# A change to a kernel

A Trainium2 kernel in Tile. Each change is traced through the code before it is run; then its result is given, and at the end why.

## The inputs

From the reference program:

~~~python
D_MODEL = 2048
BATCH = 1
SEQ = 256
DEPTH = 1
DEC_BATCH = 8
DEC_SEQ = 8
PAST_LEN = 2048
PAGE_SIZE = 128
RET_WIDTH = D_MODEL // 2
SGU_WIDTH = D_MODEL - RET_WIDTH
RET_HEADS = 8
RET_DK = RET_WIDTH // RET_HEADS
RET_DV = RET_WIDTH // RET_HEADS
SGU_GROUPS = 8
SGU_CH = SGU_WIDTH // SGU_GROUPS
CHUNK = 128
D_FF = 4 * D_MODEL
IN_WIDTH = 4 * RET_WIDTH + 2 * SGU_WIDTH
ROPE_THETA = 10000.0
EPS = 1e-6
kernel_name = "hybrid_retention_sgu_decoder_step"
_drawn_inputs = setup_inputs
def setup_inputs(seed: int = 0) -> dict:
    key = jax.random.key(seed)
    ks = jax.random.split(key, 24)
    f32 = jnp.float32
    nrm = lambda k, shape, s: jax.random.normal(k, shape, f32) * s
    return {
        "x_prompt": nrm(ks[0], (BATCH, SEQ, D_MODEL), 1.0),
        "x_sample": nrm(ks[1], (DEC_BATCH, DEC_SEQ, D_MODEL), 1.0),
        "state_ret": nrm(ks[2], (DEPTH, DEC_BATCH, RET_HEADS, RET_DK, RET_DV), 0.1),
        "c_prompt": nrm(ks[3], (BATCH, D_MODEL), 1.0),
        "c_sample": nrm(ks[4], (DEC_BATCH, D_MODEL), 1.0),
        "w_ada": nrm(ks[5], (DEPTH, D_MODEL, 6 * D_MODEL), D_MODEL ** -0.5),
        "b_ada": nrm(ks[6], (DEPTH, 6 * D_MODEL), 0.02),
        "g_pre_mix": 1.0 + nrm(ks[7], (DEPTH, D_MODEL), 0.02),
        "g_post_mix": 1.0 + nrm(ks[8], (DEPTH, D_MODEL), 0.02),
        "g_pre_ffn": 1.0 + nrm(ks[9], (DEPTH, D_MODEL), 0.02),
        "g_post_ffn": 1.0 + nrm(ks[10], (DEPTH, D_MODEL), 0.02),
        "w_in": nrm(ks[11], (DEPTH, D_MODEL, IN_WIDTH), D_MODEL ** -0.5),
        "w_s": nrm(ks[12], (DEPTH, SGU_GROUPS, CHUNK, CHUNK), 0.5 * CHUNK ** -0.5),
        "b_s": 1.0 + nrm(ks[13], (DEPTH, SGU_GROUPS, CHUNK), 0.02),
        "ln_g": 1.0 + nrm(ks[14], (DEPTH, SGU_WIDTH), 0.02),
        "ln_b": nrm(ks[15], (DEPTH, SGU_WIDTH), 0.02),
        "w_o": nrm(ks[16], (DEPTH, RET_WIDTH + SGU_WIDTH, D_MODEL), (RET_WIDTH + SGU_WIDTH) ** -0.5),
        "w_ff1": nrm(ks[17], (DEPTH, D_MODEL, D_FF), D_MODEL ** -0.5),
        "w_ff2": nrm(ks[18], (DEPTH, D_FF, D_MODEL), D_FF ** -0.5),
    }
def setup_inputs(seed=0):
    import zlib
    import numpy as np
    out = dict(_drawn_inputs(seed))
    spreads = {}
    factors = {'g_post_mix': 15.0,
     'g_pre_ffn': 54.34,
     'g_post_ffn': 81.103,
     'b_s': 61.833,
     'ln_g': 24.243,
     'ln_b': 23.996}
    for name, (base, spread) in spreads.items():
        noise = np.random.default_rng([zlib.crc32(name.encode()), seed]).standard_normal(out[name].shape)
        drawn = base * np.exp(spread * noise) if base else spread * noise
        out[name] = __import__('jax').numpy.asarray(drawn.astype(out[name].dtype))
    for name, factor in factors.items():
        out[name] = (out[name] * factor).astype(out[name].dtype)
    return out
~~~

## The kernel

This version passes the check below.

~~~python
from contextlib import ExitStack
import numpy as np
import concourse.bass as bass
from concourse import mybir
from concourse._compat import with_exitstack
F32 = mybir.dt.float32
F32R = mybir.dt.float32r
AF = mybir.ActivationFunctionType
ALU = mybir.AluOpType
P = 128
D = 2048
KB = D // P
TP = 256
NB = 8
NS = 8
TS = NB * NS
T = TP + TS
H = 8
DK = 128
PAST = 2048
FF = 4 * D
NC_FF = 4
EPS = 1e-6
NSLOT = 104
NRAW = 4
NHALF = 3
EXTRA_LAST = 16
EXTRA_G = 1
EXTRA_O = 1
GATE_AT = 17
WL_POOL = 3
NPOOL = 4
NY_G = 4
CHUNKS = [1, 1, 2, 4, 8]
N_ORDER = [40 + i for i in range(8)]
for _h in range(8):
    N_ORDER += [_h, 8 + _h, 16 + _h]
U_ORDER = [32 + i for i in range(8)]
U_EARLY = True
if U_EARLY:
    N_ORDER += U_ORDER
    G_ORDER = [24 + i for i in range(8)]
else:
    G_ORDER = U_ORDER + [24 + i for i in range(8)]
ZT = len(N_ORDER)
def _per_piece(ci):
    return 8 if ci == 0 else 16 // CHUNKS[ci]
def _w_in_pieces():
    out, k0 = [], 0
    for ci, kc in enumerate(CHUNKS):
        nt = _per_piece(ci)
        for q in range(0, ZT, nt):
            out.append((list(range(k0, k0 + kc)), N_ORDER[q : q + nt]))
        k0 += kc
    return out + [(list(range(KB)), [t]) for t in G_ORDER]
def _ada_groups():
    pre, k0 = [], 0
    for kc in CHUNKS:
        if kc == 1:
            pre.append([KB + k0, k0])
        else:
            pre += [[KB + k, KB + k + 1, k, k + 1] for k in range(k0, k0 + kc, 2)]
        k0 += kc
    gt1 = [[2 * KB + 4 * q + j for j in range(4)] for q in range(4)]
    ffn = [[4 * KB + k, 4 * KB + k + 1, 3 * KB + k, 3 * KB + k + 1] for k in range(0, KB, 2)]
    gt2 = [[5 * KB + 4 * q + j for j in range(4)] for q in range(4)]
    return pre, gt1, ffn, gt2
@with_exitstack
def hybrid_step(ctx: ExitStack, tc, A, O):
    nc = tc.nc
    slots = ctx.enter_context(tc.tile_pool(name="slots", bufs=NSLOT))
    wp = ctx.enter_context(tc.tile_pool(name="wp", bufs=2))
    cp = ctx.enter_context(tc.tile_pool(name="cp", bufs=1))
    tp = ctx.enter_context(tc.tile_pool(name="tp", bufs=4))
    ps_acc = ctx.enter_context(tc.tile_pool(name="ps_acc", bufs=4, space=bass.MemoryType.PSUM))
    ps_ada = ctx.enter_context(tc.tile_pool(name="ps_ada", bufs=1, space=bass.MemoryType.PSUM))
    ps_sm = ctx.enter_context(tc.tile_pool(name="ps_sm", bufs=3, space=bass.MemoryType.PSUM))
    uid = [0]
    def nm(s):
        uid[0] += 1
        return f"{s}_{uid[0]}"
    def slot(s="z", dt=F32, shape=(P, T)):
        return slots.tile(list(shape), dt, tag="slot", name=nm(s))
    def small(s="sm"):
        return ps_sm.tile([P, 512], F32, tag="sm", name=nm(s))
    V, S, G, PE = nc.vector, nc.scalar, nc.gpsimd, nc.tensor
    def tt(out, a, b, op, eng=None):
        (eng or V).tensor_tensor(out=out, in0=a, in1=b, op=op)
    def sam(t):
        return t[:, TP:T].rearrange("p (b s) -> p b s", b=NB)
    def smod(m, f):
        return m[:, f, 1:9].unsqueeze(2).broadcast_to([P, NB, NS])
    eps = cp.tile([P, 1], F32, name="eps")
    V.memset(eps, EPS)
    cT = cp.tile([P, KB, 9], F32, name="cT")
    S.dma_start(cT, A["c"])
    csil = cp.tile([P, KB, 32], F32, name="csil")
    V.memset(csil, 0.0)
    S.activation(csil[:, :, 0:9], cT, AF.Silu)
    warm = cp.tile([P, 1], F32, name="warm")
    S.activation(warm, csil[:, 0, 0:1], AF.Abs_reciprocal_sqrt, bias=eps)
    vec = cp.tile([P, 160], F32, name="vec")
    S.dma_start(vec, A["vec"])
    cst = cp.tile([P, A["cst"].shape[1]], F32, name="cst")
    S.dma_start(cst, A["cst"])
    ident = cst[:, 0:128]
    ones = cst[:, 128:256]
    sel = cst[:, 384:416]
    sdec = cst[:, 272:288]
    crs = cst[:, 288:352].rearrange("p (h s) -> p h s", h=H)
    bm = cst[:, 352:384].rearrange("p (q b) -> p q b", q=4)
    bada = vec[:, 0:96]
    gvec = [vec[:, 96 + 16 * i : 112 + 16 * i] for i in range(4)]
    b1 = cp.tile([P, 96], F32, name="b1")
    V.tensor_scalar_add(b1, bada, 1.0)
    A1, SH1, G1, A2, SH2, G2 = [
        cp.tile([P, KB, 9], F32, name=n) for n in ("A1", "SH1", "G1", "A2", "SH2", "G2")
    ]
    mods = [SH1, A1, G1, SH2, A2, G2]
    def rsqrt_(out, var, n):
        y, a = [slot("rq") if n == T else tp.tile([P, n], F32, tag=f"rq{n}", name=nm("rq")) for _ in range(2)]
        S.activation(y, var, AF.Abs_reciprocal_sqrt, bias=eps)
        V.scalar_tensor_tensor(out=a, in0=y, scalar=-0.5, in1=y, op0=ALU.mult, op1=ALU.mult)
        V.scalar_tensor_tensor(out=a, in0=var, scalar=EPS, in1=a, op0=ALU.add, op1=ALU.mult)
        V.scalar_tensor_tensor(out=out, in0=a, scalar=1.5, in1=y, op0=ALU.add, op1=ALU.mult)
    def mean_part(pm, q, first, last):
        PE.matmul(pm[:, :T], ones, q, start=first, stop=last)
    def mean_rsqrt(parts, pm=None):
        if pm is None:
            pm = small("pm")
            for i, q in enumerate(parts):
                mean_part(pm, q, i == 0, i == len(parts) - 1)
        r = slot("r")
        rsqrt_(r, pm[:, :T], T)
        return r
    ada_piece = [0]
    def ada_group(feats):
        ncol = P * len(feats)
        nk = 2048 // ncol
        acc = None
        for pc in range(KB // nk):
            w = wp.tile([P, 2048], F32, tag="raw", bufs=NRAW, name=nm("adaw"))
            nc.sync.dma_start(w, A["w_ada"][ada_piece[0]])
            ada_piece[0] += 1
            if acc is None:
                acc = ps_ada.tile([P, 512], F32, tag="ada", name=nm("ada"))
            for k in range(nk):
                kb = pc * nk + k
                j = kb % 4
                PE.matmul(
                    acc[32 * j : 32 * j + 32, :ncol],
                    csil[:, kb, :],
                    w[:, k * ncol : (k + 1) * ncol],
                    start=kb < 4,
                    stop=kb >= KB - 4,
                    tile_position=(0, 32 * j),
                )
            if pc == KB // nk - 1:
                nf = len(feats)
                part = wp.tile([P, 512], F32, tag="part", name=nm("part"))
                V.transpose(part[:, :ncol], acc[:, :ncol])
                pv = part[:, :ncol].rearrange("p (i q r) -> p i q r", i=nf, q=4)
                pt = small("adaT")
                for q in range(4):
                    PE.matmul(pt[32 * q : 32 * q + 32, : 9 * nf], sel, pv[:, :, q, 0:9], start=True, stop=True, tile_position=(0, 32 * q))
                for i, f in enumerate(feats):
                    six, kb = f // KB, f % KB
                    src = pt[:, 9 * i : 9 * i + 9]
                    dst = mods[six][:, kb, :]
                    if six in (0, 3):
                        V.tensor_scalar(dst, src, bada[:, f : f + 1], None, op0=ALU.add)
                    else:
                        sc = (b1 if six in (1, 4) else bada)[:, f : f + 1]
                        gi = {1: 0, 2: 1, 4: 2, 5: 3}[six]
                        V.tensor_scalar(dst, src, sc, gvec[gi][:, kb : kb + 1], op0=ALU.add, op1=ALU.mult)
            yield
    def ada_seq(groups):
        for g in groups:
            yield from ada_group(g)
    def steps(it, n):
        for _ in range(n):
            next(it, None)
    def load_w(src, ncol=KB, eng=None):
        w = wp.tile([P, 2048], F32, tag="raw", bufs=NRAW, name=nm("raw"))
        nc.sync.dma_start(w[:, : P * ncol], src)
        blocks = []
        for c0 in range(0, ncol, 8):
            n = P * min(8, ncol - c0)
            wh = wp.tile([P, 1024], F32R, tag="wh", bufs=NHALF, name=nm("wh"))
            wl = wp.tile([P, 1024], F32R, tag="wl", bufs=NHALF, name=nm("wl"))
            r = w[:, P * c0 : P * c0 + n]
            S.copy(wh[:, :n], r)
            tt(wl[:, :n], r, wh[:, :n].bitcast(F32), ALU.subtract, eng)
            for i in range(0, n, P):
                blocks.append((wh[:, i : i + P], wl[:, i : i + P]))
        return blocks
    def mm3(acc, w, a, start, stop):
        wh, wl = w
        ah, al = a
        PE.matmul(acc[:, :T], wh, ah, start=start, stop=False)
        PE.matmul(acc[:, :T], wh, al, start=False, stop=False)
        PE.matmul(acc[:, :T], wl, ah, start=False, stop=stop)
    def new_acc():
        return ps_acc.tile([P, 512], F32, tag="acc", name=nm("acc"))
    def split(src, eng=None):
        hi, lo = slot("hi", F32R), slot("lo", F32R)
        S.copy(hi, src)
        tt(lo, src, hi.bitcast(F32), ALU.subtract, eng)
        return hi, lo
    def modulate(xt, r, Am, Sm, f, eng=None):
        t = slot("mt")
        V.scalar_tensor_tensor(out=t[:, :TP], in0=xt[:, :TP], scalar=Am[:, f, 0:1], in1=r[:, :TP], op0=ALU.mult, op1=ALU.mult)
        eng = eng or G
        tt(t[:, TP:], xt[:, TP:], r[:, TP:], ALU.mult, eng)
        tt(sam(t), sam(t), smod(Am, f), ALU.mult, eng)
        tt(sam(t), sam(t), smod(Sm, f), ALU.add, eng)
        hi, lo = slot("hi", F32R), slot("lo", F32R)
        S.activation(hi[:, :TP], t[:, :TP], AF.Identity, bias=Sm[:, f, 0:1])
        S.copy(hi[:, TP:], t[:, TP:])
        hb = hi.bitcast(F32)
        V.scalar_tensor_tensor(out=lo[:, :TP], in0=t[:, :TP], scalar=Sm[:, f, 0:1], in1=hb[:, :TP], op0=ALU.add, op1=ALU.subtract)
        tt(lo[:, TP:], t[:, TP:], hb[:, TP:], ALU.subtract)
        return hi, lo
    k0s = [sum(CHUNKS[:i]) for i in range(len(CHUNKS))]
    g_pre, g_gt1, g_ffn, g_gt2 = _ada_groups()
    ada_a, ada_b = ada_seq(g_pre), ada_seq(g_gt1 + g_ffn)
    ada_c = ada_seq(g_gt2)
    x = [slot("x") for _ in range(KB)]
    for i in range(KB):
        (G if i % 3 == 2 else nc.sync).dma_start(x[i], A["x"][i])
    sqx = []
    for i in range(KB):
        sq = slot("sq")
        if i % 2 == 0:
            S.activation(sq, x[i], AF.Square)
            sqx.append(sq)
        else:
            tt(sq, x[i], x[i], ALU.mult)
            tt(sqx[-1], sqx[-1], sq, ALU.add)
            if i % 4 == 3:
                tt(sqx[-2], sqx[-2], sqx[-1], ALU.add)
                sqx.pop()
    r1 = mean_rsqrt(sqx)
    steps(ada_a, 2 * CHUNKS[0])
    gateT = [None] * 8
    rope = {}
    sg = {}
    def sgu_loads():
        def ld(n, cols, src, rows=P):
            t = slot(n)
            nc.sync.dma_start(t[:rows, :cols], src)
            return t
        sg["lng"] = [ld("lng", 256, A["ln_g"][j].partition_broadcast(P)) for j in range(4)]
        sg["lnb"] = [ld("lnb", 256, A["ln_b"][j].partition_broadcast(P)) for j in range(4)]
        sg["tri"] = ld("tri", 192, A["tri"])
        sg["ws"] = [ld("ws", 256, A["w_s"][j]) for j in range(4)]
        sg["wss"] = [ld("wss", 256, A["w_ss"][j], TS) for j in range(2)]
        sg["bs"] = [ld("bs", 256, A["b_s"][j].partition_broadcast(P)) for j in range(4)]
        for n in ("cos", "sin"):
            rope[n] = ld(n, T, A[n])
    def sgu(vs):
        lng, lnb, tri = sg["lng"], sg["lnb"], sg["tri"]
        for j in range(4):
            w = sg["ws"][j][:, :256].rearrange("p (g t) -> p g t", g=2)
            tt(w, w, tri[:, :P].unsqueeze(1).broadcast_to([P, 2, P]), ALU.mult, G)
        for j in range(2):
            w = sg["wss"][j][:TS, :256].rearrange("p (g t) -> p g t", g=4)
            tt(w, w, tri[:TS, P : P + TS].unsqueeze(1).broadcast_to([TS, 4, TS]), ALU.mult, G)
        for j in range(8):
            S.activation(vs[j], vs[j], AF.Gelu_apprx_tanh)
        rows = [P, P, TS]
        gv = [[slot("gv") for _ in range(4)] for _ in range(3)]
        st = [tp.tile([P, 4, 6], F32, tag="st", name=nm("st")) for _ in range(3)]
        mv = cp.tile([P, 3, 2], F32, name="sgu_mv")
        V.memset(mv, 1.0)
        rs = cp.tile([P, 3], F32, name="sgu_rs")
        for t in range(3):
            n = rows[t]
            for j in range(4):
                pt = small("gvT")
                for e in range(2):
                    PE.transpose(pt[:n, P * e : P * (e + 1)], vs[2 * j + e][:, P * t : P * t + n], ident)
                S.copy(gv[t][j][:n, :256], pt[:n, :256])
                V.bn_stats(st[t][:n, j, :], gv[t][j][:n, :256])
            V.bn_aggr(mv[:n, t, :], st[t][:n])
        rsqrt_(rs, mv[:, :, 1], 3)
        for t in (2, 0, 1):
            n = rows[t]
            for j in range(4):
                g = gv[t][j][:n, :256]
                V.tensor_scalar(g, g, mv[:n, t, 0:1], rs[:n, t : t + 1], op0=ALU.subtract, op1=ALU.mult)
                tt(g, g, lng[j][:n, :256], ALU.mult, G)
                tt(g, g, lnb[j][:n, :256], ALU.add, G)
                if t == 2:
                    nc.sync.dma_start(O["v"][j], g)
        sg["gv"] = gv
    def sgu_gate():
        gv = sg.pop("gv")
        for j in range(4):
            ws, wss, bs = sg["ws"][j], sg["wss"][j // 2], sg["bs"][j]
            for e in range(2):
                pg = small("gate")
                cs = slice(P * e, P * (e + 1))
                for t in range(2):
                    PE.matmul(pg[:, P * t : P * (t + 1)], gv[t][j][:, cs], ws[:, cs], start=True, stop=True)
                PE.matmul(pg[:, TP:T], gv[2][j][:TS, cs], wss[:TS, TS * (2 * (j % 2) + e) : TS * (2 * (j % 2) + e + 1)], start=True, stop=True)
                gt = slot("gate")
                tt(gt[:, :TP].rearrange("p (c t) -> p c t", c=2), pg[:, :TP].rearrange("p (c t) -> p c t", c=2),
                   bs[:, cs].unsqueeze(1).broadcast_to([P, 2, P]), ALU.add)
                tt(sam(gt), pg[:, TP:T].rearrange("p (b s) -> p b s", b=NB),
                   bs[:, P * e : P * e + NS].unsqueeze(1).broadcast_to([P, NB, NS]), ALU.add)
                gateT[2 * j + e] = gt
    def rot(q):
        sw = slot("sw")
        S.copy(sw[0:64, :], q[64:128, :])
        S.copy(sw[64:128, :], q[0:64, :])
        tt(q, q, rope["cos"], ALU.mult)
        tt(sw, sw, rope["sin"], ALU.mult)
        tt(q, q, sw, ALU.add)
    oT = [None] * 8
    q_pad = [cp.tile([P, 272], F32, name=f"q_pad{i}") for i in range(2)]
    s_pad = [cp.tile([P, P], F32, name=f"s_pad{i}") for i in range(2)]
    for t in q_pad + s_pad:
        G.memset(t, 0.0)
    def ijs(a):
        return a.rearrange("p (i j s) -> p i j s", i=2, j=4)
    def rows_ijs(a):
        return a.rearrange("p (j c) -> p j c", j=4)[:, :, 0:16].rearrange("p j (i s) -> p i j s", i=2)
    def ret_pair(qkv, pr, o, mv):
        kts, vts = slot("kts"), slot("vts")
        os_ = slot("os")
        s0s, qs = [], []
        for e in range(2):
            h = 2 * pr + e
            q, k, v = qkv[e]
            rot(q)
            rot(k)
            s0 = [slot("s0") for _ in range(4)]
            for i in range(4):
                nc.sync.dma_start(s0[i][:, :256], A["s0"][h, i])
            dm = slot("dm")
            nc.sync.dma_start(dm, A["dmask"][h])
            rw = slice(64 * e, 64 * e + 64)
            c0 = TP if e == 0 else TP - 64
            nr = 64 if e == 0 else 128
            pv = small("pv")
            for t in range(2):
                PE.transpose(pv[:, P * t : P * (t + 1)], v[:, P * t : P * (t + 1)], ident)
            PE.transpose(pv[:nr, 256:384], v[:, c0:T], ident)
            vt = slot("vt")
            V.tensor_copy(vt[:, :256], pv[:, :256])
            V.tensor_copy(vts[rw, :128], pv[rw, 256:384])
            pk = small("pk")
            for t in range(2):
                PE.transpose(pk[:, P * t : P * (t + 1)], k[:, P * t : P * (t + 1)], ident)
            PE.transpose(pk[:nr, 256:384], k[:, c0:T], ident)
            kt = slot("kt")
            for t in range(2):
                S.activation(kt[:, P * t : P * (t + 1)], pk[:, P * t : P * (t + 1)], AF.Copy, scale=sdec[:, 2 * h + t : 2 * h + t + 1])
            S.copy(kts[rw, :128], pk[rw, 256:384])
            sc = small("sc")
            PE.matmul(sc[:, 0:256], k[:, 0:128], q[:, 0:256], start=True, stop=True)
            PE.matmul(sc[:, 256:384], k[:, 128:256], q[:, 128:256], start=True, stop=True)
            PE.matmul(sc[:nr, 384:448], k[:, c0:T], q[:, TP:T], start=True, stop=True)
            sT, sT1, sp = slot("sT"), slot("sT1"), s_pad[pr % 2]
            tt(sT[:, :256], sc[:, :256], dm[:, :256], ALU.mult)
            tt(sT1[:, :128], sc[:, 256:384], dm[:, :128], ALU.mult)
            tt(rows_ijs(sp[rw, :]), ijs(sc[rw, 384:448]), ijs(dm[rw, TP:T]), ALU.mult)
            qp = q_pad[e]
            tt(qp[:].rearrange("p (i r) -> p i r", i=2)[:, :, 0:128].rearrange("p i (j c) -> p i j c", j=4)[:, :, :, 0:8],
               ijs(q[:, TP:T]), crs[:, h, :].unsqueeze(1).unsqueeze(1).broadcast_to([P, 2, 4, NS]), ALU.mult)
            po = small("po")
            PE.matmul(po[:, 0:128], sT[:, 0:128], vt[:, 0:128], start=True, stop=True)
            PE.matmul(po[:, 128:256], sT[:, 128:256], vt[:, 0:128], start=True, stop=False)
            PE.matmul(po[:, 128:256], sT1[:, 0:128], vt[:, 128:256], start=False, stop=True)
            PE.matmul(po[:, 256:384], sp[rw, :], vts[rw, :128], start=True, stop=False)
            for i in range(2):
                for j in range(4):
                    b = 4 * i + j
                    PE.matmul(po[32 * j : 32 * j + 32, 256:384], qp[:, 128 * i + 32 * j : 128 * i + 32 * j + 32],
                              s0[b // 2][:, P * (b % 2) : P * (b % 2) + P], start=False, stop=i == 1, tile_position=(0, 32 * j))
            later.append((h, kt, vt))
            o[h] = slot("o")
            S.copy(o[h][:, :256], po[:, :256])
            S.copy(os_[:, P * e : P * (e + 1)], po[:, 256:384])
            s6 = tp.tile([P, 3, 6], F32, tag="st6", name=nm("st6"))
            m_ = mv[:, h % 4]
            for t in range(2):
                V.bn_stats(s6[:, t, :], o[h][:, P * t : P * (t + 1)])
                V.bn_aggr(m_[:, t, :], s6[:, t, :])
            V.bn_stats(s6[:, 2, :], os_[:, P * e : P * (e + 1)])
            V.bn_aggr(m_[:, 2, :], s6[:, 2, :])
            s0s.append(s0)
        for i in range(4):
            ve = slot("ve")
            tt(ve[:, :256].rearrange("p (b e) -> p b e", b=2), vts[:, :128].unsqueeze(1).broadcast_to([P, 2, P]),
               bm[:, pr, 2 * i : 2 * i + 2].unsqueeze(2).broadcast_to([P, 2, P]), ALU.mult, G)
            pns = [small("pn") for _ in range(2)]
            for e in range(2):
                rw = slice(64 * e, 64 * e + 64)
                PE.matmul(pns[e][:, :256], kts[rw, :128], ve[rw, :256], start=True, stop=True)
            for e in range(2):
                h = 2 * pr + e
                g8 = float((1.0 - 2.0 ** (-5.0 - h)) ** NS)
                sb = s0s[e][i][:, :256]
                V.scalar_tensor_tensor(out=sb, in0=sb, scalar=g8, in1=pns[e][:, :256], op0=ALU.mult, op1=ALU.add)
                nc.sync.dma_start(O["ss"][h, i], sb)
        return os_
    later = []
    def prompt_state():
        h, kt, vt = later.pop(0)
        pp = small("pp")
        for t in range(2):
            PE.matmul(pp[:, :P], kt[:, P * t : P * (t + 1)], vt[:, P * t : P * (t + 1)], start=t == 0, stop=t == 1)
        st = slot("stp")
        S.copy(st[:, :P], pp[:, :P])
        nc.sync.dma_start(O["sp"][h], st[:, :P])
    def ret_norm(hs, o, oss, mv):
        rs = tp.tile([P, 12], F32, tag="rs12", name=nm("rs12"))
        rsqrt_(rs, mv[:].rearrange("p h t c -> p (h t) c")[:, :, 1], 12)
        for h in hs:
            os_ = oss[(h % 4) // 2]
            pt = small("oT")
            for t in range(3):
                src = o[h][:, P * t : P * (t + 1)] if t < 2 else os_[:, P * (h % 2) : P * (h % 2) + P]
                i = 3 * (h % 4) + t
                V.tensor_scalar(src, src, mv[:, h % 4, t, 0:1], rs[:, i : i + 1], op0=ALU.subtract, op1=ALU.mult)
                PE.transpose(pt[:, P * t : P * (t + 1)], src, ident)
            ot = slot("oT")
            S.copy(ot[:, :TP], pt[:, :TP])
            V.tensor_copy(ijs(ot[:, TP:]), rows_ijs(pt[:, 256:384]))
            oT[h] = ot
    z = {}
    hx = []
    pend = {"o": {}, "oss": [], "mv": None}
    mix = [None] * KB
    def mix_u(j, src):
        a = slot("act")
        S.activation(a, src, AF.Gelu_apprx_tanh)
        tt(a, a, gateT[j], ALU.mult)
        mix[8 + j] = split(a)
    def mix_g(j, src):
        a = slot("act")
        S.activation(a, src, AF.Silu)
        tt(a, a, oT[j], ALU.mult)
        mix[j] = split(a)
    def after_tile(ti):
        if ti == 7:
            sgu([z.pop(t) for t in N_ORDER[:8]])
        elif ti == GATE_AT:
            sgu_gate()
        elif ti >= 32:
            mix_u(ti - 32, z.pop(N_ORDER[ti]))
        elif ti > 7 and (ti - 8) % 6 == 5:
            pr = (ti - 8) // 6
            qkv = [[z.pop(c * 8 + 2 * pr + e) for c in range(3)] for e in range(2)]
            if pr % 2 == 0:
                pend["o"], pend["oss"] = {}, []
                pend["mv"] = tp.tile([P, 4, 3, 2], F32, tag="mv", bufs=2, name=nm("mv"))
            pend["oss"].append(ret_pair(qkv, pr, pend["o"], pend["mv"]))
            if pr % 2 == 1:
                ret_norm([2 * pr - 2, 2 * pr - 1, 2 * pr, 2 * pr + 1], pend["o"], pend["oss"], pend["mv"])
    pieces = _w_in_pieces()
    offs = [0]
    for ks, ts_ in pieces:
        offs.append(offs[-1] + P * P * len(ks) * len(ts_))
    def w_in_piece(i):
        ks, ts_ = pieces[i]
        n = len(ks) * len(ts_)
        return load_w(A["w_in"][offs[i] : offs[i + 1]].rearrange("(p c) -> p c", p=P), n, G if i < WL_POOL else V)
    piece = 0
    for ci, kc in enumerate(CHUNKS):
        k0 = k0s[ci]
        last = ci == len(CHUNKS) - 1
        for k in range(k0, k0 + kc):
            hx.append(modulate(x[k], r1, A1, SH1, k, V if ci == 0 else G))
        if last:
            sgu_loads()
        nt = _per_piece(ci)
        npc = -(-ZT // nt)
        extra = 2 * CHUNKS[ci + 1] if not last else EXTRA_LAST
        done = 0
        for g in range(npc):
            w = w_in_piece(piece)
            piece += 1
            want = extra * (g + 1) // npc
            steps(ada_b if last else ada_a, want - done)
            done = want
            for t in range(min(nt, ZT - g * nt)):
                ti = g * nt + t
                f = N_ORDER[ti]
                acc = new_acc()
                for k in range(kc):
                    mm3(acc, w[t * kc + k], hx[k0 + k], k == 0, k == kc - 1)
                if ci == 0:
                    z[f] = slot("z")
                    if ti % 3 == 2:
                        V.tensor_copy(z[f], acc[:, :T])
                    else:
                        S.copy(z[f], acc[:, :T])
                elif kc == 1 and ti % 2 == 0:
                    tmp = slot("zt")
                    S.copy(tmp, acc[:, :T])
                    tt(z[f], z[f], tmp, ALU.add, G)
                else:
                    tt(z[f], z[f], acc[:, :T], ALU.add)
                if last:
                    after_tile(ti)
    for gi, f in enumerate(G_ORDER):
        w = w_in_piece(piece)
        piece += 1
        steps(ada_b, EXTRA_G)
        acc = new_acc()
        for k in range(KB):
            mm3(acc, w[k], hx[k], k == 0, k == KB - 1)
        (mix_u if f >= 32 else mix_g)(f % 8, acc[:, :T])
    def project(name, base, n, act, order, first4, extra, done, w0=None):
        m = 0
        while m < n:
            if m == 0 and first4:
                accs = [new_acc() for _ in range(4)]
                for pc in range(4):
                    w = w0 if w0 and pc == 0 else load_w(A[name][base + pc])
                    extra()
                    for kk in range(4):
                        k = order[4 * pc + kk]
                        for i in range(4):
                            mm3(accs[i], w[4 * kk + i], act[k], pc == 0 and kk == 0, pc == 3 and kk == 3)
                for i in range(4):
                    done(i, accs[i])
                m = 4
                continue
            w = load_w(A[name][base + m])
            extra()
            acc = new_acc()
            for i in range(KB):
                k = order[i]
                mm3(acc, w[k], act[k], i == 0, i == KB - 1)
            done(m, acc)
            m += 1
    xs = [None] * KB
    gm = [None] * KB
    sums = {}
    def add_sq(key, src, final):
        sq = slot("sq")
        S.activation(sq, src, AF.Square)
        if key not in sums:
            sums[key] = [sq]
        elif final:
            sums[key].append(sq)
        else:
            tt(sums[key][0], sums[key][0], sq, ALU.add, G)
    def scale_by(src, Gm, f):
        t = slot("gm")
        V.tensor_scalar(t[:, :TP], src[:, :TP], Gm[:, f, 0:1], None, op0=ALU.mult)
        tt(sam(t), src[:, TP:T].rearrange("p (b s) -> p b s", b=NB), smod(Gm, f), ALU.mult)
        return t
    def done_o(m, acc):
        add_sq("m", acc[:, :T], m == KB - 1)
        gm[m] = scale_by(acc, G1, m)
        xs[m] = slot("x")
        nc.sync.dma_start(xs[m], A["x"][m])
    ks_o = list(range(8, 16)) + list(range(8))
    nat = list(range(KB))
    project("w_o", 0, KB, mix, ks_o, True, lambda: steps(ada_b, EXTRA_O), done_o)
    w0 = load_w(A["w_ff1"][0])
    rm = mean_rsqrt(sums["m"])
    x1 = xs
    pm1 = small("pm")
    for f in list(range(KB - NPOOL, KB)) + list(range(KB - NPOOL)):
        e = V if f < KB - NPOOL else G
        tt(gm[f], gm[f], rm, ALU.mult, e)
        tt(xs[f], xs[f], gm[f], ALU.add, e)
        if e is G:
            tt(gm[f], x1[f], x1[f], ALU.mult, G)
        else:
            S.activation(gm[f], x1[f], AF.Square)
            if f % 4 == 3:
                steps(ada_b, 1)
            if f % 3 == 2:
                for _ in range(2):
                    prompt_state()
    while later:
        prompt_state()
    for f in range(KB):
        mean_part(pm1, gm[f], f == 0, f == KB - 1)
    r2 = mean_rsqrt(None, pm1)
    steps(ada_b, 100)
    h2 = [modulate(x1[f], r2, A2, SH2, f) for f in range(KB)]
    facc = [None] * KB
    for c in range(NC_FF):
        act = [None] * KB
        def done_1(m, acc):
            rl, a = slot("rl"), slot("a")
            S.activation(rl, acc[:, :T], AF.Relu)
            tt(a, rl, rl, ALU.mult, G)
            act[m] = split(a)
        project("w_ff1", 16 * c, KB, h2, nat, c == 0, lambda: steps(ada_c, 1) if c < 2 else None, done_1, w0 if c == 0 else None)
        def done_2(m, acc):
            if c == 0:
                facc[m] = slot("f")
                S.copy(facc[m], acc[:, :T])
                return
            tt(facc[m], facc[m], acc[:, :T], ALU.add)
            if c == NC_FF - 1:
                add_sq("f", facc[m], m == KB - 1)
                facc[m] = scale_by(facc[m], G2, m)
        project("w_ff2", 16 * c, KB, act, nat, False, lambda: None, done_2)
    rf = mean_rsqrt(sums["f"])
    for f in list(range(KB - NY_G, KB)) + list(range(KB - NY_G)):
        e = G if f >= KB - NY_G else V
        tt(facc[f], facc[f], rf, ALU.mult, e)
        tt(facc[f], facc[f], x1[f], ALU.add, e)
        (S if f % 2 else nc.sync).dma_start(O["y"][f], facc[f])
def _consts():
    f4 = np.float32
    inv = f4(1.0) / (10000.0 ** (np.arange(0, DK, 2) / DK)).astype(f4)
    pos = np.concatenate([np.arange(TP), np.tile(PAST + np.arange(NS), NB)]).astype(f4)
    ang = (inv[:, None] * pos[None, :]).astype(f4)
    cos = np.concatenate([np.cos(ang)] * 2, 0).astype(f4)
    sin = np.concatenate([-np.sin(ang), np.sin(ang)], 0).astype(f4)
    gam = 1.0 - 2.0 ** (-5.0 - np.arange(H, dtype=np.float64))
    sc = DK ** -0.5
    dm = np.zeros((H, P, T))
    m, n = np.arange(P)[:, None], np.arange(TP)[None, :]
    sb, ss = np.divmod(np.arange(TS), NS)
    same = (sb[:, None] == sb[None, :]) & (ss[None, :] >= ss[:, None])
    for h in range(H):
        dm[h, :, :TP] = np.where(n >= m, gam[h] ** np.maximum(n - m, 0), 0.0) * sc
        blk = np.where(same, gam[h] ** np.maximum(ss[None, :] - ss[:, None], 0), 0.0) * sc
        dm[h, :TS, TP:] = blk
        dm[h, TS:, TP:] = blk
    cst = np.zeros((P, 416))
    cst[:, 0:128] = np.eye(P)
    cst[:, 128:256] = 1.0 / D
    cst[:, 384:416] = np.tile(np.eye(32), (4, 1))
    for h in range(H):
        for t in range(2):
            cst[:, 272 + 2 * h + t] = gam[h] ** (TP - 1 - (P * t + np.arange(P))) * sc
        cst[:, 288 + 8 * h : 296 + 8 * h] = gam[h] ** (np.arange(NS) + 1.0)
    for pr in range(4):
        for b in range(NB):
            for e in range(2):
                col = np.where(sb == b, gam[2 * pr + e] ** (NS - 1.0 - ss), 0.0) * sc
                cst[64 * e : 64 * e + 64, 352 + 8 * pr + b] = col
    tri = np.zeros((P, 192))
    tri[:, :P] = np.arange(P)[None, :] >= np.arange(P)[:, None]
    tri[:TS, P:] = same
    return {"cos": cos, "sin": sin, "dmask": dm.astype(f4), "cst": cst.astype(f4), "tri": tri.astype(f4)}
def _layout(i):
    g = {k: np.asarray(v) for k, v in i.items()}
    f = np.ascontiguousarray
    r = _consts()
    x = np.concatenate([g["x_prompt"].reshape(TP, D), g["x_sample"].reshape(TS, D)], 0)
    r["x"] = f(x.T).reshape(KB, P, T)
    c = np.concatenate([g["c_prompt"].reshape(1, D), g["c_sample"].reshape(NB, D)], 0)
    r["c"] = f(c.T.reshape(KB, P, 9).transpose(1, 0, 2))
    vecs = [g["b_ada"], g["g_pre_mix"], g["g_post_mix"], g["g_pre_ffn"], g["g_post_ffn"]]
    r["vec"] = f(np.concatenate([v.reshape(-1, P) for v in vecs], 0).T)
    r["ln_g"] = f(g["ln_g"].reshape(4, 256))
    r["ln_b"] = f(g["ln_b"].reshape(4, 256))
    ws = g["w_s"][0]
    r["w_s"] = f(ws.transpose(2, 0, 1).reshape(P, 4, 256).transpose(1, 0, 2))
    wss = np.tile(ws[:, :NS, :NS].transpose(2, 0, 1), (NB, 1, NB))
    r["w_ss"] = f(wss.reshape(TS, 2, 256).transpose(1, 0, 2))
    r["b_s"] = f(g["b_s"].reshape(4, 256))
    s0 = g["state_ret"][0].reshape(4, 2, H, DK, DK)
    r["s0"] = f(s0.transpose(2, 0, 3, 1, 4).reshape(H, 4, P, 256))
    wa = g["w_ada"][0].reshape(KB, P, 96, P)
    out = []
    for gr in sum(_ada_groups(), []):
        nk = 16 // len(gr)
        blk = wa[:, :, gr, :].reshape(KB // nk, nk, P, len(gr) * P)
        out.append(blk.transpose(0, 2, 1, 3).reshape(KB // nk, P, 2048))
    r["w_ada"] = f(np.concatenate(out, 0))
    wi = g["w_in"][0].reshape(KB, P, 48, P)
    out = []
    for ks, ts_ in _w_in_pieces():
        out.append(wi[ks][:, :, ts_, :].transpose(1, 2, 0, 3).reshape(-1))
    r["w_in"] = f(np.concatenate(out, 0))
    def full(w, order, first4):
        k, n = w.shape
        w4 = w.reshape(KB, P, n // P, P)
        out = w4.transpose(2, 1, 0, 3).reshape(n // P, P, 2048).copy()
        if first4:
            for pc in range(4):
                ks = order[4 * pc : 4 * pc + 4]
                out[pc] = w4[ks][:, :, :4, :].transpose(1, 0, 2, 3).reshape(P, 2048)
        return out
    nat = list(range(KB))
    r["w_o"] = f(full(g["w_o"][0], list(range(8, 16)) + list(range(8)), True))
    r["w_ff1"] = f(full(g["w_ff1"][0], nat, True))
    w2 = g["w_ff2"][0]
    r["w_ff2"] = f(np.concatenate([full(w2[D * c : D * (c + 1)], nat, False) for c in range(NC_FF)], 0))
    return r
_OUTS = {
    "y": (KB, P, T),
    "sp": (H, P, P),
    "ss": (H, 4, P, 256),
    "v": (4, TS, 256),
}
def kernel(**inputs):
    import concourse.bacc as _bacc
    import concourse.tile as _tile
    from concourse.bass_utils import run_bass_kernel_spmd as _run
    nc = _bacc.Bacc("TRN2", target_bir_lowering=False, num_devices=1)
    arrays, A, O = {}, {}, {}
    for name, a in _layout(inputs).items():
        arrays[f"in_{name}_dram"] = a
        A[name] = nc.dram_tensor(f"in_{name}_dram", a.shape, mybir.dt.from_np(a.dtype), kind="ExternalInput").ap()
    for name, shape in _OUTS.items():
        O[name] = nc.dram_tensor(f"out_{name}_dram", shape, F32, kind="ExternalOutput").ap()
    with _tile.TileContext(nc) as tc:
        hybrid_step(tc, A, O)
    r = _run(nc, [arrays], core_ids=[0])
    o = {k: np.asarray(r.results[0][f"out_{k}_dram"]) for k in _OUTS}
    y = o["y"].reshape(D, T).T
    yp = np.ascontiguousarray(y[:TP]).reshape(1, TP, D)
    ys = np.ascontiguousarray(y[TP:]).reshape(NB, NS, D)
    sp = o["sp"].reshape(1, 1, H, DK, DK)
    ss = o["ss"].reshape(H, 4, P, 2, P).transpose(1, 3, 0, 2, 4).reshape(1, NB, H, DK, DK)
    v = o["v"].transpose(1, 0, 2).reshape(1, NB, NS, 1024)
    return yp, ys, np.ascontiguousarray(sp), np.ascontiguousarray(ss), np.ascontiguousarray(v)
~~~

## The check

Each version is built for the chip and then run in the instruction-level simulator with its race detector on. The run must end, and the outputs must be finite and agree with the reference within bounds. A version can fail by a data race, a semaphore race, a deadlock, NaN or inf, wrong values, a read of memory that it has not written, or a refusal by the build. The simulator fills memory that was never written with NaN and refuses most reads of bytes that still belong to an earlier tile. Tile gives a tile its slot at its first write; tiles of one tag take their slots in the order in which the code first writes them, while other ready work may be reordered; a deadlock over slots is found when the kernel is built. The race detector takes semaphore waits and drains, with what follows from them, as order. Queue order serves between TensorE's matmuls and transposes, except in the row-tile case below; on another engine it does not order a compute instruction's write after an earlier compute instruction's read, whatever the distance. It also counts as data races, when nothing orders them, two engines on one PSUM bank and 32-partition quadrant, reads included; two matmuls from different row tiles of one tiling mode into one bank and quadrant; and two Pool instructions in which different Q7 cores both read or both write the same 16 partitions, the cores being counted from each operand's start partition. A wait on an engine's compute instruction covers its earlier compute instructions. Most reads of SBUF or PSUM bytes last written under another tensor's name are refused, padding included.

## Change 1, to the kernel above

~~~diff
--- before.py
+++ after.py
@@ -21,16 +21,13 @@
 FF = 4 * D
 NC_FF = 4
 EPS = 1e-6
-NSLOT = 104
+NSLOT = 90
 NRAW = 4
 NHALF = 3
 EXTRA_LAST = 16
 EXTRA_G = 1
 EXTRA_O = 1
 GATE_AT = 17
-WL_POOL = 3
-NPOOL = 4
-NY_G = 4
 CHUNKS = [1, 1, 2, 4, 8]
 N_ORDER = [40 + i for i in range(8)]
 for _h in range(8):
@@ -69,6 +66,7 @@
 def hybrid_step(ctx: ExitStack, tc, A, O):
     nc = tc.nc
     slots = ctx.enter_context(tc.tile_pool(name="slots", bufs=NSLOT))
+    quads = ctx.enter_context(tc.tile_pool(name="quads", bufs=4))
     wp = ctx.enter_context(tc.tile_pool(name="wp", bufs=2))
     cp = ctx.enter_context(tc.tile_pool(name="cp", bufs=1))
     tp = ctx.enter_context(tc.tile_pool(name="tp", bufs=4))
@@ -81,6 +79,8 @@
         return f"{s}_{uid[0]}"
     def slot(s="z", dt=F32, shape=(P, T)):
         return slots.tile(list(shape), dt, tag="slot", name=nm(s))
+    def quad(s):
+        return quads.tile([P, 4, T], F32, tag="quad", name=nm(s))
     def small(s="sm"):
         return ps_sm.tile([P, 512], F32, tag="sm", name=nm(s))
     V, S, G, PE = nc.vector, nc.scalar, nc.gpsimd, nc.tensor
@@ -225,22 +225,20 @@
     g_pre, g_gt1, g_ffn, g_gt2 = _ada_groups()
     ada_a, ada_b = ada_seq(g_pre), ada_seq(g_gt1 + g_ffn)
     ada_c = ada_seq(g_gt2)
-    x = [slot("x") for _ in range(KB)]
-    for i in range(KB):
-        (G if i % 3 == 2 else nc.sync).dma_start(x[i], A["x"][i])
-    sqx = []
-    for i in range(KB):
-        sq = slot("sq")
-        if i % 2 == 0:
-            S.activation(sq, x[i], AF.Square)
-            sqx.append(sq)
-        else:
-            tt(sq, x[i], x[i], ALU.mult)
-            tt(sqx[-1], sqx[-1], sq, ALU.add)
-            if i % 4 == 3:
-                tt(sqx[-2], sqx[-2], sqx[-1], ALU.add)
-                sqx.pop()
-    r1 = mean_rsqrt(sqx)
+    xq = [quad("x") for _ in range(4)]
+    x = [xq[i // 4][:, i % 4, :] for i in range(KB)]
+    for i in range(4):
+        nc.sync.dma_start(xq[i], A["x"][i])
+    pm0 = small("pm")
+    for i in range(4):
+        sa = wp.tile([P, 2, T], F32, tag="wh", bufs=NHALF, name=nm("sqa"))
+        sb = wp.tile([P, 2, T], F32, tag="wl", bufs=NHALF, name=nm("sqb"))
+        S.activation(sa, xq[i][:, 0:2, :], AF.Square)
+        tt(sb, xq[i][:, 2:4, :], xq[i][:, 2:4, :], ALU.mult)
+        tt(sa, sa, sb, ALU.add)
+        for j in range(2):
+            mean_part(pm0, sa[:, j, :], i + j == 0, i == 3 and j == 1)
+    r1 = mean_rsqrt(None, pm0)
     steps(ada_a, 2 * CHUNKS[0])
     gateT = [None] * 8
     rope = {}
@@ -250,18 +248,20 @@
             t = slot(n)
             nc.sync.dma_start(t[:rows, :cols], src)
             return t
-        sg["lng"] = [ld("lng", 256, A["ln_g"][j].partition_broadcast(P)) for j in range(4)]
-        sg["lnb"] = [ld("lnb", 256, A["ln_b"][j].partition_broadcast(P)) for j in range(4)]
+        def row4(n, src):
+            t = quad(n)
+            nc.sync.dma_start(t[:, :, :256], src)
+            return t
+        sg["lng"] = row4("lng", A["ln_g"].partition_broadcast(P))
+        sg["lnb"] = row4("lnb", A["ln_b"].partition_broadcast(P))
         sg["tri"] = ld("tri", 192, A["tri"])
-        sg["ws"] = [ld("ws", 256, A["w_s"][j]) for j in range(4)]
+        sg["ws"] = row4("ws", A["w_s"])
         sg["wss"] = [ld("wss", 256, A["w_ss"][j], TS) for j in range(2)]
-        sg["bs"] = [ld("bs", 256, A["b_s"][j].partition_broadcast(P)) for j in range(4)]
-        for n in ("cos", "sin"):
-            rope[n] = ld(n, T, A[n])
+        sg["bs"] = row4("bs", A["b_s"].partition_broadcast(P))
     def sgu(vs):
         lng, lnb, tri = sg["lng"], sg["lnb"], sg["tri"]
         for j in range(4):
-            w = sg["ws"][j][:, :256].rearrange("p (g t) -> p g t", g=2)
+            w = sg["ws"][:, j, :256].rearrange("p (g t) -> p g t", g=2)
             tt(w, w, tri[:, :P].unsqueeze(1).broadcast_to([P, 2, P]), ALU.mult, G)
         for j in range(2):
             w = sg["wss"][j][:TS, :256].rearrange("p (g t) -> p g t", g=4)
@@ -289,15 +289,15 @@
             for j in range(4):
                 g = gv[t][j][:n, :256]
                 V.tensor_scalar(g, g, mv[:n, t, 0:1], rs[:n, t : t + 1], op0=ALU.subtract, op1=ALU.mult)
-                tt(g, g, lng[j][:n, :256], ALU.mult, G)
-                tt(g, g, lnb[j][:n, :256], ALU.add, G)
+                tt(g, g, lng[:n, j, :256], ALU.mult, G)
+                tt(g, g, lnb[:n, j, :256], ALU.add, G)
                 if t == 2:
                     nc.sync.dma_start(O["v"][j], g)
         sg["gv"] = gv
     def sgu_gate():
         gv = sg.pop("gv")
         for j in range(4):
-            ws, wss, bs = sg["ws"][j], sg["wss"][j // 2], sg["bs"][j]
+            ws, wss, bs = sg["ws"][:, j, :], sg["wss"][j // 2], sg["bs"][:, j, :]
             for e in range(2):
                 pg = small("gate")
                 cs = slice(P * e, P * (e + 1))
@@ -329,15 +329,15 @@
     def ret_pair(qkv, pr, o, mv):
         kts, vts = slot("kts"), slot("vts")
         os_ = slot("os")
-        s0s, qs = [], []
+        s0s, s0qs = [], []
         for e in range(2):
             h = 2 * pr + e
             q, k, v = qkv[e]
             rot(q)
             rot(k)
-            s0 = [slot("s0") for _ in range(4)]
-            for i in range(4):
-                nc.sync.dma_start(s0[i][:, :256], A["s0"][h, i])
+            s0q = quad("s0")
+            nc.sync.dma_start(s0q[:, :, :256], A["s0"][h])
+            s0 = [s0q[:, i, :] for i in range(4)]
             dm = slot("dm")
             nc.sync.dma_start(dm, A["dmask"][h])
             rw = slice(64 * e, 64 * e + 64)
@@ -391,6 +391,7 @@
             V.bn_stats(s6[:, 2, :], os_[:, P * e : P * (e + 1)])
             V.bn_aggr(m_[:, 2, :], s6[:, 2, :])
             s0s.append(s0)
+            s0qs.append(s0q)
         for i in range(4):
             ve = slot("ve")
             tt(ve[:, :256].rearrange("p (b e) -> p b e", b=2), vts[:, :128].unsqueeze(1).broadcast_to([P, 2, P]),
@@ -404,7 +405,8 @@
                 g8 = float((1.0 - 2.0 ** (-5.0 - h)) ** NS)
                 sb = s0s[e][i][:, :256]
                 V.scalar_tensor_tensor(out=sb, in0=sb, scalar=g8, in1=pns[e][:, :256], op0=ALU.mult, op1=ALU.add)
-                nc.sync.dma_start(O["ss"][h, i], sb)
+                if i == 3:
+                    nc.sync.dma_start(O["ss"][h], s0qs[e][:, :, :256])
         return os_
     later = []
     def prompt_state():
@@ -447,6 +449,9 @@
     def after_tile(ti):
         if ti == 7:
             sgu([z.pop(t) for t in N_ORDER[:8]])
+            for n in ("cos", "sin"):
+                rope[n] = slot(n)
+                nc.sync.dma_start(rope[n], A[n])
         elif ti == GATE_AT:
             sgu_gate()
         elif ti >= 32:
@@ -467,7 +472,7 @@
     def w_in_piece(i):
         ks, ts_ = pieces[i]
         n = len(ks) * len(ts_)
-        return load_w(A["w_in"][offs[i] : offs[i + 1]].rearrange("(p c) -> p c", p=P), n, G if i < WL_POOL else V)
+        return load_w(A["w_in"][offs[i] : offs[i + 1]].rearrange("(p c) -> p c", p=P), n)
     piece = 0
     for ci, kc in enumerate(CHUNKS):
         k0 = k0s[ci]
@@ -538,7 +543,7 @@
                 mm3(acc, w[k], act[k], i == 0, i == KB - 1)
             done(m, acc)
             m += 1
-    xs = [None] * KB
+    xs = [None] * 4
     gm = [None] * KB
     sums = {}
     def add_sq(key, src, final):
@@ -558,32 +563,29 @@
     def done_o(m, acc):
         add_sq("m", acc[:, :T], m == KB - 1)
         gm[m] = scale_by(acc, G1, m)
-        xs[m] = slot("x")
-        nc.sync.dma_start(xs[m], A["x"][m])
+        if m % 4 == 0:
+            xs[m // 4] = quad("xs")
+            nc.sync.dma_start(xs[m // 4], A["x"][m // 4])
     ks_o = list(range(8, 16)) + list(range(8))
     nat = list(range(KB))
+    S.activation(warm, csil[:, 0, 0:1], AF.Abs_reciprocal_sqrt, bias=eps)
     project("w_o", 0, KB, mix, ks_o, True, lambda: steps(ada_b, EXTRA_O), done_o)
     w0 = load_w(A["w_ff1"][0])
     rm = mean_rsqrt(sums["m"])
-    x1 = xs
+    x1 = [xs[f // 4][:, f % 4, :] for f in range(KB)]
     pm1 = small("pm")
-    for f in list(range(KB - NPOOL, KB)) + list(range(KB - NPOOL)):
-        e = V if f < KB - NPOOL else G
-        tt(gm[f], gm[f], rm, ALU.mult, e)
-        tt(xs[f], xs[f], gm[f], ALU.add, e)
-        if e is G:
-            tt(gm[f], x1[f], x1[f], ALU.mult, G)
-        else:
-            S.activation(gm[f], x1[f], AF.Square)
-            if f % 4 == 3:
-                steps(ada_b, 1)
-            if f % 3 == 2:
-                for _ in range(2):
-                    prompt_state()
+    for f in range(KB):
+        tt(gm[f], gm[f], rm, ALU.mult)
+        tt(x1[f], x1[f], gm[f], ALU.add)
+        S.activation(gm[f], x1[f], AF.Square)
+        mean_part(pm1, gm[f], f == 0, f == KB - 1)
+        if f % 4 == 3:
+            steps(ada_b, 1)
+        if f % 4 == 1:
+            for _ in range(2):
+                prompt_state()
     while later:
         prompt_state()
-    for f in range(KB):
-        mean_part(pm1, gm[f], f == 0, f == KB - 1)
     r2 = mean_rsqrt(None, pm1)
     steps(ada_b, 100)
     h2 = [modulate(x1[f], r2, A2, SH2, f) for f in range(KB)]
@@ -607,10 +609,9 @@
                 facc[m] = scale_by(facc[m], G2, m)
         project("w_ff2", 16 * c, KB, act, nat, False, lambda: None, done_2)
     rf = mean_rsqrt(sums["f"])
-    for f in list(range(KB - NY_G, KB)) + list(range(KB - NY_G)):
-        e = G if f >= KB - NY_G else V
-        tt(facc[f], facc[f], rf, ALU.mult, e)
-        tt(facc[f], facc[f], x1[f], ALU.add, e)
+    for f in range(KB):
+        tt(facc[f], facc[f], rf, ALU.mult)
+        tt(facc[f], facc[f], x1[f], ALU.add)
         (S if f % 2 else nc.sync).dma_start(O["y"][f], facc[f])
 def _consts():
     f4 = np.float32
@@ -652,7 +653,7 @@
     f = np.ascontiguousarray
     r = _consts()
     x = np.concatenate([g["x_prompt"].reshape(TP, D), g["x_sample"].reshape(TS, D)], 0)
-    r["x"] = f(x.T).reshape(KB, P, T)
+    r["x"] = f(x.T.reshape(4, 4, P, T).transpose(0, 2, 1, 3))
     c = np.concatenate([g["c_prompt"].reshape(1, D), g["c_sample"].reshape(NB, D)], 0)
     r["c"] = f(c.T.reshape(KB, P, 9).transpose(1, 0, 2))
     vecs = [g["b_ada"], g["g_pre_mix"], g["g_post_mix"], g["g_pre_ffn"], g["g_post_ffn"]]
@@ -660,12 +661,12 @@
     r["ln_g"] = f(g["ln_g"].reshape(4, 256))
     r["ln_b"] = f(g["ln_b"].reshape(4, 256))
     ws = g["w_s"][0]
-    r["w_s"] = f(ws.transpose(2, 0, 1).reshape(P, 4, 256).transpose(1, 0, 2))
+    r["w_s"] = f(ws.transpose(2, 0, 1).reshape(P, 4, 256))
     wss = np.tile(ws[:, :NS, :NS].transpose(2, 0, 1), (NB, 1, NB))
     r["w_ss"] = f(wss.reshape(TS, 2, 256).transpose(1, 0, 2))
     r["b_s"] = f(g["b_s"].reshape(4, 256))
     s0 = g["state_ret"][0].reshape(4, 2, H, DK, DK)
-    r["s0"] = f(s0.transpose(2, 0, 3, 1, 4).reshape(H, 4, P, 256))
+    r["s0"] = f(s0.transpose(2, 3, 0, 1, 4).reshape(H, P, 4, 256))
     wa = g["w_ada"][0].reshape(KB, P, 96, P)
     out = []
     for gr in sum(_ada_groups(), []):
@@ -696,7 +697,7 @@
 _OUTS = {
     "y": (KB, P, T),
     "sp": (H, P, P),
-    "ss": (H, 4, P, 256),
+    "ss": (H, P, 4, 256),
     "v": (4, TS, 256),
 }
 def kernel(**inputs):
@@ -718,6 +719,6 @@
     yp = np.ascontiguousarray(y[:TP]).reshape(1, TP, D)
     ys = np.ascontiguousarray(y[TP:]).reshape(NB, NS, D)
     sp = o["sp"].reshape(1, 1, H, DK, DK)
-    ss = o["ss"].reshape(H, 4, P, 2, P).transpose(1, 3, 0, 2, 4).reshape(1, NB, H, DK, DK)
+    ss = o["ss"].reshape(H, P, 4, 2, P).transpose(2, 3, 0, 1, 4).reshape(1, NB, H, DK, DK)
     v = o["v"].transpose(1, 0, 2).reshape(1, NB, NS, 1024)
     return yp, ys, np.ascontiguousarray(sp), np.ascontiguousarray(ss), np.ascontiguousarray(v)
~~~

### Trace

1. Hunks, in order.
- `NSLOT` 104 to 90; `WL_POOL`, `NPOOL`, `NY_G` removed.
- New pool `quads`, tag `quad`, 4 slots of [128, 4, 320] fp32.
- x loaded as four quads; squares in tags `wh`/`wl`; `pm0` (tag `sm`) accumulates.
- `lng`, `lnb`, `ws`, `bs` become quads; the rope loads move to `ti == 7`.
- `s0` becomes one quad per head; the `ss` store is one DMA per head.
- `w_in_piece` always uses VectorE.
- `xs` become four quads; an extra `warm` activation.
- Residual loops run on VectorE in order, with `mean_part(pm1, ...)` and `prompt_state` interleaved.
- Host layouts of x, `w_s`, `s0`, `ss`.

2. SBUF per partition. A slot is 320 × 4 = 1280 bytes. Before: 104 × 1280 = 133,120. After: 90 × 1280 + 4 × 5120 = 135,680, a growth of 2,560. Others: `raw` 32,768; `wh` and `wl` 24,576 (`sa`, `sb` are 2,560 bytes, under the 4,096 tag size); `part` 4,096. In `cp`: `cT` 576, `csil` 2,048, `vec` 640, `cst` 1,664, `b1` 384, mods 3,456, `q_pad` 2,176, `s_pad` 1,024, small tiles about 130, total 12,098. `tp` is about 1,700. Sum: 135,680 + 61,440 + 12,098 + 1,700 = 210,918. The Trainium skill, "SBUF — State Buffer", gives about 208 KiB usable, 212,992 bytes. About 2,000 bytes remain before padding, so it fits narrowly.

3. The first norm. `sa` holds the squares of blocks 0:2 plus those of 2:4, so two matmuls per quad cover four blocks. `i + j == 0` starts only the first, and `i == 3 and j == 1` stops the eighth. `sa` for i = 3 needs the slot of i = 0, whose readers are two matmuls that depend only on x and `cst`. The first `load_w` tiles come later in the code. Layout: `xq[i][:, j, :]` is block 4i + j, which equals `x[i // 4][:, i % 4]`.

4. Order of first writes in tag `quad`: `xq` 0..3, `lng`, `lnb`, `ws`, `bs`, eight `s0`, four `xs`. `xq[0]` is last read by `modulate` of k = 3 (chunk 2), `xq[1]` by k = 7, and `xq[2]`, `xq[3]` by the modulates of chunk 4, which stand before `if last: sgu_loads()`. All four SGU quads get slots once k = 8..15 are modulated. Those modulates need `A1`, `SH1` from `ada_a`, whose DMAs stand earlier in the code.

5. Does the first `s0` find a slot? `ret_pair` runs when `(ti - 8) % 6 == 5`: ti = 13, 19, 25, 31. `sgu_gate` runs at `GATE_AT = 17`. At ti = 13, `ws` and `bs` are still held, since `sgu_gate` reads them. `lng` and `lnb` are last read in `sgu` at ti = 7, by `tt(g, g, lnb[:n, j, :256], ALU.add, G)`. So heads 0 and 1 take those two slots, and both are needed together in the `pns` loop. Exactly two are free, which suffices. At ti = 19, heads 2 and 3 take the slots of `ws` and `bs`, or of heads 0 and 1 after their `O["ss"]` stores. No release depends on later code.

6. The `xs` quads. `done_o` allocates at m = 0, 4, 8, 12. All four live until the final loop, and no later `quad(...)` call exists. They wait for the last `s0` stores, issued at ti = 31 and earlier. `x1[f]` is first read after `project` returns, and the DMA writes the whole quad under the name `xs`.

7. Partial writes. `row4` writes `t[:, :, :256]`. Readers: `lng[:n, j, :256]`, `ws[:, cs]` and `bs[:, cs]` with `cs` up to column 256, and `bs[:, P*e : P*e + NS]` up to 136. For `s0`: `s0[b // 2][:, P*(b%2) : P*(b%2) + P]` up to 256, `sb` is `[:, :256]`, and the store reads `s0qs[e][:, :, :256]`. Columns 256:320 are never read. The store at i == 3 follows all four updates of that quad, and Tile tracks the read after those writes. The builder's `partition_broadcast` on a [4, 256] source is not printed; [128, 4, 256] is the shape the destination needs.

8. Layouts. `s0` axes (i, b, h, dk, dv) become (h, dk, i, b, dv): batch 2i + b sits in row i, columns 128b, as `b // 2` and `b % 2` expect. The inverse `transpose(2, 3, 0, 1, 4)` of (h, p, i, b, dv) gives (i, b, h, p, dv). `w_s` as [128, 4, 256] is the old array without its last transpose, and `[:, j, :]` picks the same groups.

9. Peak of tag `slot` against 90. During chunk 4, `z` holds 40 and `hx` 32, together 72. `r1` is released after the modulates; `tri` and two `wss` bring 75. In `sgu` the twelve `gv` are written while the eight `vs` are still read through t = 2, giving 87. `rsqrt_(rs, ..., 3)` uses `tp`. After the transposes `vs` frees eight, giving 79, and `cos`, `sin` bring 81. Even if those two are given early, the count is 89. `tri` is free after the masks, so 80.

10. `ret_pair` at ti = 13, from 80 (z 32, hx 32, gv 12, wss 2, rope 2). Head 0: `sw` is transient, then `dm`, `vt`, `vts` give 83 and v frees (82); `kt`, `kts` 84; `sT`, `sT1` 86; q, k, `dm` free (83); `o`, `os_` 85; `sT`, `sT1` free (83). Head 1: `dm`, `vt` 85, v frees (84); `kt` 85; `sT`, `sT1` 87; three free (84); `o` 85; 83 after release. `ve` adds one, and `kts`, `vts` then free: 81. The peak is 87.

11. Later trips. At ti = 17 the gate tiles arrive two per j: 83 before `gv[*][0]` frees three, ending at 81 + 8 − 12 − 2 = 75. Pair 1 peaks near 82, and `ret_norm` swaps six tiles for four `oT`. From ti = 32 each `mix_u` frees a `z` and a gate for two tiles. At `G_ORDER`: hx 32, `kt`/`vt` 16, mix 16, `oT` 8 give 72, rising to about 81. In `w_o`: mix 32, 16, `gm` 16 and sums, about 67. In the FFN: `h2` 32, act 32, `facc` 16 give 80, and with `rl` and `a` about 81. Every peak stays below 90.

12. PSUM tag `sm`, 3 slots. `pm1` is first written at f = 0 and held to `r2`. The `pp` and `adaT` tiles in between each release after their own copy, using the other two slots. Does an interleaved `start` clear the bits of `pm1`? The Trainium skill, "PSUM — Partial Sum Buffer", limits the clear to the bank holding the output, and live tiles occupy separate banks. `f % 4 == 1` runs four times, two pops each, eight for the eight heads.

13. The extra `warm` write follows an earlier write on ScalarE, a dependency Tile tracks per tile, and nothing reads it. Removed GpSimd work moves to VectorE with `eng or V`, SBUF operands from partition 0. The kernel holds no hand-written waits to lose.

14. Weighing. No fault is certain. The riskiest new access is the `s0` quad DMA at ti = 13, when `ws` and `bs` hold two of four slots; the last reads of `lng` and `lnb` in `sgu` at ti = 7 close it. The remaining doubts are the SBUF margin of about 2,000 bytes and the slot peak of 87 to 89 against 90. The forecast is a pass.

Verdict before the run: it passes the check (chance of passing: 70 in 100).

### Result

The version passed the check. It also gave the right result on a Trainium2 chip.

## Why change 1 passed

A near version deadlocked:

~~~text
DeadlockException: Deadlock detected!
Tile kt_574_2949 (needed by I-2950, InstActivation from kernel.py::359) is waiting for a slot of tag 'slot' of pool 'slots' (bufs=90); all of that tag's slots are held by cos_515_2628, dm_570_2936, gv_486_2501, gv_487_2502, gv_488_2503, gv_489_2504, gv_490_2505, gv_491_2506, gv_492_2507, gv_493_2508, gv_494_2509, gv_495_2510, gv_496_2511, gv_497_2512, hi_126_498, hi_209_811, hi_212_822, hi_23_187, hi_294_1275, hi_297_1286, hi_300_1297, hi_303_1308, hi_424_2123, hi_427_2134, hi_430_2145, hi_433_2156, hi_436_2167, hi_439_2178, hi_442_2189, hi_445_2200, kt_557_2879, kts_544_2843, lo_127_499, lo_2 [cut]
[cut]
~~~

From that version to this one:

~~~diff
--- before.py
+++ after.py
@@ -330,5 +330,5 @@
         kts, vts = slot("kts"), slot("vts")
         os_ = slot("os")
-        s0s, qs = [], []
+        s0s, s0qs = [], []
         for e in range(2):
             h = 2 * pr + e
@@ -336,7 +336,7 @@
             rot(q)
             rot(k)
-            s0 = [slot("s0") for _ in range(4)]
-            for i in range(4):
-                nc.sync.dma_start(s0[i][:, :256], A["s0"][h, i])
+            s0q = quad("s0")
+            nc.sync.dma_start(s0q[:, :, :256], A["s0"][h])
+            s0 = [s0q[:, i, :] for i in range(4)]
             dm = slot("dm")
             nc.sync.dma_start(dm, A["dmask"][h])
@@ -392,4 +392,5 @@
             V.bn_aggr(m_[:, 2, :], s6[:, 2, :])
             s0s.append(s0)
+            s0qs.append(s0q)
         for i in range(4):
             ve = slot("ve")
@@ -405,5 +406,6 @@
                 sb = s0s[e][i][:, :256]
                 V.scalar_tensor_tensor(out=sb, in0=sb, scalar=g8, in1=pns[e][:, :256], op0=ALU.mult, op1=ALU.add)
-                nc.sync.dma_start(O["ss"][h, i], sb)
+                if i == 3:
+                    nc.sync.dma_start(O["ss"][h], s0qs[e][:, :, :256])
         return os_
     later = []
@@ -665,5 +667,5 @@
     r["b_s"] = f(g["b_s"].reshape(4, 256))
     s0 = g["state_ret"][0].reshape(4, 2, H, DK, DK)
-    r["s0"] = f(s0.transpose(2, 0, 3, 1, 4).reshape(H, 4, P, 256))
+    r["s0"] = f(s0.transpose(2, 3, 0, 1, 4).reshape(H, P, 4, 256))
     wa = g["w_ada"][0].reshape(KB, P, 96, P)
     out = []
@@ -696,5 +698,5 @@
     "y": (KB, P, T),
     "sp": (H, P, P),
-    "ss": (H, 4, P, 256),
+    "ss": (H, P, 4, 256),
     "v": (4, TS, 256),
 }
@@ -718,5 +720,5 @@
     ys = np.ascontiguousarray(y[TP:]).reshape(NB, NS, D)
     sp = o["sp"].reshape(1, 1, H, DK, DK)
-    ss = o["ss"].reshape(H, 4, P, 2, P).transpose(1, 3, 0, 2, 4).reshape(1, NB, H, DK, DK)
+    ss = o["ss"].reshape(H, P, 4, 2, P).transpose(2, 3, 0, 1, 4).reshape(1, NB, H, DK, DK)
     v = o["v"].transpose(1, 0, 2).reshape(1, NB, NS, 1024)
     return yp, ys, np.ascontiguousarray(sp), np.ascontiguousarray(ss), np.ascontiguousarray(v)
~~~

The tightest place is tag `slot` after `NSLOT = 90`, in the first `ret_pair` call (ti = 13). `s0q = quad("s0")` keeps it right.

The rule is in the message: a tile waits when all 90 slots of its tag are held. By the `nm` counter, `kt_574` is head 1's `kt`, and `gv_486` to `gv_497` are still live, so `sgu_gate` has not run.

The list of holders is cut; a recount from the code gives `hx` 32, `z` 26, `gv` 12, `wss` 2, rope 2, head 0's `vt`, `kt`, `o` with `vts`, `kts`, `os_` 6, head 1's `dm`, `vt` 2. That is 82. The near version's `s0 = [slot("s0") for _ in range(4)]` adds 8 for two heads: 90, so `kt` is the 91st. The `s0` tiles are freed only in the `pns` loop, whose `ve` tiles follow `kt` in the tag's order. The build found this deadlock, so no program reached a chip.

With `s0` in `quads`, `kt`, `sT`, `sT1` need 85. The two quads take the slots that `lng` and `lnb` leave after `sgu`, while `ws` and `bs` hold the others.

The original kernel had the same `slot("s0")` line; `NSLOT = 104` covered its need of 101.

The trace in hindsight. The forecast was right. Steps 5 and 10 decided it.

Several counts ran high. Step 9, "giving 87": `tri` is free after the masks and each `vs` pair before `gv[2][j]` is written, so the peak is 82. Step 10, "The peak is 87": `k` is last read by the `sc` matmuls, before `sT`, giving 86 in code order and 85 needed. Step 11, "83 before `gv[*][0]` frees three": they free before the second `gt`, so 82. Step 9's "the count is 89", repeated in step 14, is also false: `cos` and `sin` follow the last `gv` in the tag's order, when all `vs` are free, giving 80. Step 13 sends all removed GpSimd work to VectorE, but the squares of `x1` went to ScalarE and the x loads to `nc.sync`.

Step 14 ranked the quad DMA riskiest; the near run failed on tag `slot`. Step 7 rested on the unprinted `partition_broadcast`, step 2 on an estimate of `tp`. The result settles both, and the slot doubt.

To carry over. When a change shrinks a shared tag's `bufs` and moves tiles to a new pool, count the live tiles of both tags at the point where long-held tiles overlap a helper's temporaries. Free each tile at its last access, read or write, and check that, where all slots of a tag are held, not every release depends on a tile written later in the same tag.
